# A change to a kernel

A Trainium2 kernel in raw Bass. Each change is traced through the code before it is run; then its result is given, and at the end why.

## The inputs

From the reference program:

~~~python
D_MODEL = 1024
BATCH = 1
SEQ = 1024
DEPTH = 1
MIX_WIDTH = D_MODEL
ATTN_WIDTH = MIX_WIDTH // 2
RET_WIDTH = MIX_WIDTH - ATTN_WIDTH
HEAD_DIM = 64
N_Q_HEADS = ATTN_WIDTH // HEAD_DIM
N_KV_HEADS = 2
GQA_GROUP = N_Q_HEADS // N_KV_HEADS
WINDOW = 128
BLOCK = 128
RET_HEADS = 4
RET_DK = RET_WIDTH // RET_HEADS
RET_DV = RET_WIDTH // RET_HEADS
CHUNK = 128
D_FF = 4 * D_MODEL
EPS = 1e-6
NEG_INF = -1e30
IN_SPLITS = (ATTN_WIDTH, N_KV_HEADS * HEAD_DIM, N_KV_HEADS * HEAD_DIM, RET_HEADS * RET_DK, RET_HEADS * RET_DK, RET_HEADS * RET_DV, RET_WIDTH)
IN_WIDTH = ATTN_WIDTH + 2 * N_KV_HEADS * HEAD_DIM + 2 * RET_HEADS * RET_DK + RET_HEADS * RET_DV + RET_WIDTH
kernel_name = 'hybrid_swa_sink_retention_adaln_block'
_drawn_inputs = setup_inputs
def setup_inputs(seed: int = 0) -> dict:
    key = jax.random.key(seed)
    ks = jax.random.split(key, 14)
    f32 = jnp.float32
    def normal(k, shape, scale):
        return jax.random.normal(k, shape, f32) * scale
    return {
        'x': normal(ks[0], (BATCH, SEQ, D_MODEL), 1.0),
        'c': normal(ks[1], (BATCH, D_MODEL), 1.0),
        'norm1_g': 1.0 + normal(ks[2], (DEPTH, D_MODEL), 0.05),
        'norm2_g': 1.0 + normal(ks[3], (DEPTH, D_MODEL), 0.05),
        'w_ada': normal(ks[4], (DEPTH, D_MODEL, 6 * D_MODEL), 0.5 * D_MODEL ** -0.5),
        'b_ada': normal(ks[5], (DEPTH, 6 * D_MODEL), 0.02),
        'w_in': normal(ks[6], (DEPTH, D_MODEL, IN_WIDTH), D_MODEL ** -0.5),
        'q_norm_g': 1.0 + normal(ks[7], (DEPTH, HEAD_DIM), 0.05),
        'k_norm_g': 1.0 + normal(ks[8], (DEPTH, HEAD_DIM), 0.05),
        'sinks': normal(ks[9], (DEPTH, N_Q_HEADS), 0.5),
        'ret_norm_g': 1.0 + normal(ks[10], (DEPTH, RET_WIDTH), 0.05),
        'w_out': normal(ks[11], (DEPTH, MIX_WIDTH, D_MODEL), MIX_WIDTH ** -0.5),
        'w_mlp1': normal(ks[12], (DEPTH, D_MODEL, D_FF), D_MODEL ** -0.5),
        'w_mlp2': normal(ks[13], (DEPTH, D_FF, D_MODEL), D_FF ** -0.5),
    }
def setup_inputs(seed=0):
    import zlib
    import numpy as np
    out = dict(_drawn_inputs(seed))
    spreads = {}
    factors = {'norm1_g': 3.787,
     'q_norm_g': 8.0,
     'k_norm_g': 8.0,
     'sinks': 200.0,
     'ret_norm_g': 7.364,
     'norm2_g': 8.0}
    for name, (base, spread) in spreads.items():
        noise = np.random.default_rng([zlib.crc32(name.encode()), seed]).standard_normal(out[name].shape)
        drawn = base * np.exp(spread * noise) if base else spread * noise
        out[name] = __import__('jax').numpy.asarray(drawn.astype(out[name].dtype))
    for name, factor in factors.items():
        out[name] = (out[name] * factor).astype(out[name].dtype)
    return out
~~~

## The kernel

This version passes the check below. Parts that the changes do not touch are left out, as marked.

~~~python
from contextlib import ExitStack
import concourse.bass as bass
from concourse import mybir
F32 = mybir.dt.float32
F32R = mybir.dt.float32r
ALU = mybir.AluOpType
ACT = mybir.ActivationFunctionType
AX_X = mybir.AxisListType.X
P = 128
D = 1024
S = 1024
KT = D // P
NB = S // P
HALF = 512
HEAD = 64
NQ, NKV = 8, 2
# ... lines 17 to 21 left out
TK, TV, TQ, RQ, RK, RG, RV = 0, 1, 2, 6, 10, 14, 18
N_PROJ = IN_W // P
N_OUT = D // P
XS = 4
QUARTERS = 4
HK = KT // 2
# ... lines 28 to 33 left out
C_ID, C_BLK, C_DIST, C_DEC, C_QDEC, C_KDEC = 0, 128, 256, 512, 1024, 1536
C_CHUNK = 1540
C_SLOPE = 1544
C_W = 1552
V_C, V_BADA, V_N1, V_N2, V_RET, V_QG, V_KG, V_ROWS = 0, 8, 56, 64, 72, 76, 77, 78
# ... lines 39 to 55 left out
def hybrid_layer(nc, x, c, norm1_g, norm2_g, w_ada, b_ada, w_in, q_norm_g, k_norm_g, sinks,
                 ret_norm_g, w_out, w_mlp1, w_mlp2, consts, x_spill, out):
    ctx = ExitStack()
    with ctx:
        KB = 1024
        BASE = 16512
        ACTS, REG, WTS, TMP = BASE, BASE + 64 * KB, BASE + 160 * KB, BASE + 184 * KB
        def at(name, shape, off, dt=F32):
# ... lines 64 to 70 stand in the diff
        hid_lo = at("hid_lo", [KT, S], REG + 64 * KB, F32R)
        w_raw = at("w_raw", [2, KT, P], WTS)
        w_hi = at("w_hi", [2, KT, P], WTS + 8 * KB, F32R)
        w_lo = at("w_lo", [2, KT, P], WTS + 16 * KB, F32R)
        cst = at("cst", [C_W], TMP)
        small = {}
        o = TMP + C_W * 4
        for name, *shape in (("vec", V_ROWS), ("ct", KT), ("ada", 6 * KT), ("a1", KT), ("a2", KT), ("qg8", 1), ("eps", 1),
# ... lines 79 to 83 left out
        vec, ct, ada, a1, a2, qg8, eps, ss, sd8, rs8, sink, nsink = (
            small[k] for k in ("vec", "ct", "ada", "a1", "a2", "qg8", "eps", "ss", "sd8", "rs8", "sink", "nsink"))
        sdn, rqn = small["sdn"], small["rqn"]
        mx, nm, es, ex, den, rd, bn, mv, rsd, rri, nmr = (
            small[k] for k in ("mx", "nm", "es", "ex", "den", "rd", "bn", "mv", "rsd", "rri", "nmr"))
        TMPB = o
        assert TMPB + 16 * KB <= 229368, TMPB + 16 * KB - 229368
# ... lines 91 to 102 stand in the diff
        pr = [at("pr0", [GQA, 2 * P], TMPB), at("pr1", [GQA, 2 * P], TMPB + 4 * KB)]
        prt = at("prt", [2, NKV, GQA * P], TMPB + 8 * KB)
        vnat = at("vnat", [NB, P], REG + (8 + 4 * TV) * KB)
        kdn = at("kdn", [RH, P], TMPB)
        rvn = at("rvn", [RH, P], TMPB + 2 * KB)
        inn = at("inn", [RH, P], TMPB + 4 * KB)
        inn0 = at("inn0", [RH, P], ACTS + 62 * KB)
        qd = at("qd", [RH, P], TMPB + 6 * KB)
# ... lines 111 to 125 left out
        ps = ctx.enter_context(nc.psum_tensor("ps", [P, 8, HALF], F32))
        ident = cst[:, C_ID:C_ID + P]
# ... lines 128 to 130 left out
        HALVES = [slice(0, HALF), slice(HALF, S)]
        def flat(ap):
            return ap.rearrange("p a b -> p (a b)")
        def bank_pair(slot):
            return flat(ps[:, 2 * slot:2 * slot + 2, :])
        def tile_of(tensor, m):
            return flat(tensor[:, bass.ds(m, 1), :])
        def tokens(n):
            return slice(n * P, (n + 1) * P)
        def sem(name):
            return ctx.enter_context(nc.semaphore(name))
# ... lines 142 to 148 stand in the diff
        s_last = sem("last_tile_stored")
        s_back = [sem(f"x_back_{m}") for m in range(KT)]
        s_whi, s_wlo = sem("w_hi_ready"), sem("w_lo_ready")
        s_mmp, s_mma, s_mmb, s_mmm = (sem(n) for n in ("proj_done", "out_a_done", "out_b_done", "mlp_done"))
# ... lines 153 to 162 stand in the diff
        s_qsq, s_sdn, s_rqn = sem("q_sums"), sem("q_sd"), sem("q_rms_inverse")
        s_gate, s_last0 = sem("ret_gate_ready"), sem("last_proj_first_half_done")
        s_vtr, s_vn = sem("v_transposed"), sem("v_natural")
        s_sc, s_add, s_nm, s_exp, s_pn = (sem("scores_done"), sem("scores_biased"), sem("neg_max_ready"),
                                          sem("exp_done"), sem("probs_ready"))
        s_pt, s_pe, s_pv, s_ao = (sem("probs_transposed"), sem("probs_t_ready"), sem("attention_done"),
                                  sem("attention_stored"))
        s_ahi, s_amix = sem("attention_hi"), sem("attention_split")
        s_rt, s_rvn, s_kdn = sem("ret_kv_transposed"), sem("ret_v_natural"), sem("ret_k_natural")
# ... lines 172 to 182 left out
        def wait(eng, s, v):
            if not isinstance(v, int) or v > 0:
                eng.wait_ge(s, v)
        def wait_used(eng, t, mlp=False):
# ... lines 187 to 190 left out
            elif t >= 0:
                eng.wait_ge(s_mmp, t + 1)
        def n_loads(t):
            return 2 if TQ <= t < TQ + GQA or T_A <= t < T_B else 1
        def loaded(t):
            return 16 * sum(n_loads(v) for v in range(t % 2, t + 1, 2))
        def k_tiles(t):
            return HK if isinstance(t, int) and T_A <= t < T_M else KT
        def pairs(eng, t0, n, step):
            assert t0 >= T_M and t0 + 2 * n < N_TILES
# ... lines 201 to 207 stand in the diff
        ADA_TURN = {KT * (j + 1) // ADA_OPS + 1: j for j in range(4)}
        assert max(ADA_TURN) < RV and NU == N_PROJ - T_ATT
        OUT_A = [(0, 0), (1, 0), (0, 1), (1, 1)] + [(m, half) for m in range(2, N_OUT) for half in range(2)]
        NORM2_UNITS = {N_OUT + 2: 1, N_OUT + 3: 2, N_OUT + 4: 1, N_OUT + 5: 1, N_OUT + 6: 1, N_OUT + 7: 2}
        assert sum(NORM2_UNITS.values()) == KT
        @block.sync
# ... lines 214 to 231 stand in the diff
            w_out_r = w_out[0][NQ * HEAD:, :].rearrange("(k p) n -> p k n", p=P)
            w1_k = w_mlp1[0].rearrange("(k p) n -> p k n", p=P)
# ... lines 234 to 239 stand in the diff
                    for g in range(NKV):
                        col = (t - TQ) * HEAD
                        sp.dma_start(w_raw[:, t % 2, :, g * HEAD:(g + 1) * HEAD],
                                     w_in_q[:, :, g, col:col + HEAD]).then_inc(s_raw[t % 2], 16)
                elif t < N_PROJ:
# ... lines 245 to 247 left out
                elif t < T_B:
                    for g in range(NKV):
                        sp.dma_start(w_raw[g * HEAD:(g + 1) * HEAD, t % 2, 0:HK, :],
                                     w_out_q[g][:, :, tokens(t - T_A)]).then_inc(s_raw[t % 2], 16)
# ... lines 252 to 257 stand in the diff
                                   (T_M + (q * 2 + 1) * KT, w2_k[:, q, :, :])):
                    with sp.Fori(0, KT // 2) as i:
                        for s in range(2):
                            sp.wait_ge(s_wlo, i * 2 + (first + s - 1))
                            load(s, src[:, :, bass.ds(i * 2 * P + s * P, P)])
            for half in range(2):
                sp.wait_ge(s_ost, KT + half)
                blocks = slice(half * NB // 2, (half + 1) * NB // 2)
                sp.dma_start(out_t[:, blocks, tokens(KT - 1)], ost[1][:, blocks, :]).then_inc(s_last, 16)
            sp.wait_ge(s_last, 32)
        @block.gpsimd
        def _(pool):
            pool.dma_start(vrow[V_BADA:V_BADA + 48, :], b_ada.rearrange("l (t p) -> (l t) p", p=P)).then_inc(s_vrow, 16)
            pool.dma_start(vrow[V_N1:V_N1 + KT, :], norm1_g.rearrange("l (t p) -> (l t) p", p=P)).then_inc(s_vrow, 16)
            pool.dma_start(vrow[V_N2:V_N2 + KT, :], norm2_g.rearrange("l (t p) -> (l t) p", p=P)).then_inc(s_vrow, 16)
            pool.dma_start(vrow[V_RET:V_RET + RH, :], ret_norm_g.rearrange("l (t p) -> (l t) p", p=P)).then_inc(s_vrow, 16)
            for row, g in ((V_QG, q_norm_g), (V_KG, k_norm_g)):
                for half in range(2):
                    pool.dma_start(vrow[row:row + 1, half * HEAD:(half + 1) * HEAD], g).then_inc(s_vrow, 16)
            pool.dma_start(sink[:, :], sinks[0].partition_broadcast(P)).then_inc(s_sink, 16)
            pool.wait_ge(s_vec, 1)
            pool.tensor_scalar(qg8[:, :], vec[:, V_QG:V_QG + 1], HEAD ** -0.5, vec[:, V_KG:V_KG + 1], ALU.mult,
# ... lines 280 to 302 stand in the diff
                load_ada2(u)
                if 2 <= u < KT + 2:
                    pool.dma_start(x_spill[u - 2], xt[:, u - 2, :]).then_inc(s_spill, 16)
# ... lines 306 to 308 left out
            pool.wait_ge(s_acc, ACC1 + 4 * KT)
# ... lines 310 to 344 left out
        def _(pe):
            def passes(bank, wh, wl, hi, lo, first, last):
                pe.matmul(bank, wh, hi, start=first, stop=False)
                pe.matmul(bank, wh, lo, start=False, stop=False)
                return pe.matmul(bank, wl, hi, start=False, stop=last)
            def chain(bank, slot, hi, lo, cols, ks, koff=0, before=None, wh=w_hi, wl=w_lo):
                for k in range(ks):
                    if before is not None:
                        before(k)
                    mm = passes(bank, wh[:, slot, k, :], wl[:, slot, k, :], hi[:, koff + k, cols], lo[:, koff + k, cols],
                                k == 0, k == ks - 1)
                return mm
            def both_tiles(half, part_there, lag=0, done=None):
                for step in range(KT + lag):
                    for s, k in ((0, step), (1, step - lag)):
                        if not 0 <= k < KT:
                            continue
                        if s == 0:
                            part_there(half * KT + k)
                        mm = passes(ps[:, 2 * s + half, :], w_hi[:, s, k, :], w_lo[:, s, k, :], act_hi[:, k, HALVES[half]],
                                    act_lo[:, k, HALVES[half]], k == 0, k == KT - 1)
                        if done is not None and k == KT - 1:
# ... lines 367 to 401 stand in the diff
                    pe.matmul(ps[:, 4 + half, :], blk, sqb[:, half, :], start=True, stop=True).then_inc(s_qss, 1)
            def q_sums(t):
                p = t - TQ
                pe.wait_ge(s_sdq, 1)
                pe.wait_ge(s_sqb, 2 * p + 4)
                for n in range(NB):
                    mm = pe.matmul(ps[:, 4, (p * NB + n) * NKV:(p * NB + n + 1) * NKV], sqb[:, n // HK, tokens(n % HK)],
                                   blk2, start=True, stop=True)
                mm.then_inc(s_qsq, 1)
            def turn_v():
                pe.wait_ge(s_evp, TV + 1)
                for n in range(NB):
                    tr = pe.transpose(ps[:, 6 + n // 4, (n % 4) * P:(n % 4 + 1) * P], proj[:, TV, tokens(n)], ident)
                tr.then_inc(s_vtr, 1)
            def scores(n):
                lo = 0 if n else P
                if n == 0:
                    pe.wait_ge(s_qn, 2)
# ... lines 420 to 426 stand in the diff
                    for g in range(NKV):
                        rows = slice(g * HEAD, (g + 1) * HEAD)
                        mm = pe.matmul(ps[:, 4 + 2 * g + p // 2, (p % 2) * 256 + lo:(p % 2) * 256 + 256],
                                       proj[rows, TQ + p, tokens(n)],
                                       proj[rows, TK, (n - 1) * P + lo:(n + 1) * P], start=True, stop=True)
# ... lines 432 to 438 stand in the diff
                            tr = pe.transpose(ps[:, 4 + 2 * b + g, tokens(p)], pr[g][:, p, b * P:(b + 1) * P], ident)
                tr.then_inc(s_pt, 1)
            def attend(n):
                pe.wait_ge(s_pe, n + 1)
                for b in ((0, 1) if n else (1,)):
                    for g in range(NKV):
# ... lines 445 to 466 stand in the diff
                pe.wait_ge(s_evp, t - 1)
                for half in range(2):
# ... lines 469 to 474 stand in the diff
                            j = ADA_TURN[t]
                            pe.wait_ge(s_acc, ACC1 + KT * (j + 1))
                            pe.wait_ge(s_vn, 1)
                            wait(pe, s_add, u + 1)
                            ada_turn(j, 6)
                        if (half, k) == (0, 4) and u >= 2 and u % 2 == 0:
                            probs_turn(u // 2 - 1)
                        if (half, k) == (1, 0) and u >= 2 and u % 2 == 0:
                            attend(u // 2 - 1)
                        if (half, k) == (1, 4) and u >= 0 and u % 2 == 0:
                            scores(u // 2)
                        if (t, half, k) == (N_PROJ - 1, 1, 7):
                            probs_turn(NB - 1)
                    mm = chain(ps[:, 2 * slot + half, :], slot, act_hi, act_lo, HALVES[half], KT, 0, before)
# ... lines 489 to 491 left out
            def ret_in(n):
# ... lines 493 to 496 left out
                for h in range(RH):
                    tr = pe.transpose(ps[:, 3, tokens(h)], proj[:, RV + h, tokens(n)], ident)
# ... lines 499 to 502 left out
                for h in range(RH):
                    mm = pe.matmul(ps[:, 4, tokens(h)], proj[:, RK + h, tokens(n)], proj[:, RQ + h, tokens(n)],
                                   start=True, stop=True)
                mm.then_inc(s_in, 1)
            def ret_kv(n):
# ... lines 508 to 510 left out
                for h in range(RH):
                    mm = pe.matmul(ps[:, 6, tokens(h)], kdn[:, h, :], rvn[:, h, :], start=True, stop=True)
# ... lines 513 to 538 left out
                def before(k):
                    if m == 0:
                        pe.wait_ge(s_amix, half * HK + k + 1)
# ... lines 542 to 578 left out
                def before(k):
                    if (b, k) == (N_OUT + 1, 1):
                        x1_sums(0)
# ... lines 582 to 612 left out
            def turn(m, halves=(0, 1), evacuated=0):
                pe.wait_ge(s_evm, m + (N_TILES - KT - T_M + 1 + evacuated))
                wait(pe, s_ost, m)
                for half in halves:
                    for n in range(NB // 2):
                        tr = pe.transpose(ps[:, 4 + half, tokens(n)], fin[:, tokens(half * NB // 2 + n)], ident)
# ... lines 619 to 629 left out
            def before(k):
                if k == 0:
                    turn(KT - 2)
                if k == 5:
                    turn(KT - 1, (0,))
# ... lines 635 to 637 left out
        def _(act):
            def split_hi(t, slot, count, mlp=False):
                ks = k_tiles(t)
                act.wait_ge(s_raw[slot], count)
                if isinstance(t, int) and T_B <= t < T_M:
                    act.activation(wo_hi[:, t - T_B, :, :], w_raw[:, slot, 0:ks, :], ACT.Copy).then_inc(s_whi, 1)
                    return
                wait_used(act, t - 2, mlp)
                act.activation(w_hi[:, slot, 0:ks, :], w_raw[:, slot, 0:ks, :], ACT.Copy).then_inc(s_whi, 1)
# ... lines 647 to 677 stand in the diff
                    act.activation(sdq[:, half, :], ps[:, 4 + half, :], ACT.Sqrt, bias=eps[:, :],
                                   scale=1.0 / HEAD).then_inc(s_sdq, 1)
            def q_sd():
                act.wait_ge(s_qsq, GQA)
                act.activation(sdn[:, :, :].rearrange("p n (g q) -> p q n g", g=NKV),
                               ps[:, 4, 0:NB * NQ].rearrange("p (q n g) -> p q n g", q=GQA, n=NB), ACT.Sqrt, bias=eps[:, :],
                               scale=1.0 / HEAD).then_inc(s_sdn, 1)
# ... lines 685 to 692 left out
            def exps(u):
# ... lines 694 to 697 left out
                for p in range(GQA):
                    h = i * GQA + p
                    act.activation(pr[i][:, p, lo:], pr[i][:, p, lo:], ACT.Exp, bias=nm[:, i, p:p + 1],
                                   scale=rqn[:, n, h:h + 1], accum_out=den[:, i, p:p + 1])
# ... lines 702 to 708 left out
            def attn_store(n):
                act.wait_ge(s_pv, n + 1)
                act.activation(proj[:, TQ:TQ + GQA, tokens(n)], ps[:, 7, :].rearrange("p (k n) -> p k n", k=GQA),
                               ACT.Copy).then_inc(s_ao, 1)
            def attn_hi(half):
                for k in range(HK):
                    act.wait_ge(s_ao, (half + 1) * NB // 2)
                    act.activation(act_hi[:, k, HALVES[half]], proj[:, TQ + k, HALVES[half]], ACT.Copy).then_inc(s_ahi, 1)
            for t in range(N_PROJ):
# ... lines 718 to 724 stand in the diff
                if t == TV + 2:
                    act.wait_ge(s_vtr, 1)
                    act.activation(flat(vnat[:, :, :]), flat(ps[:, 6:8, :]), ACT.Copy).then_inc(s_vn, 1)
# ... lines 728 to 730 left out
                if u >= 2 and u % 2 == 0:
                    probs_copy(u // 2 - 1)
                    attn_store(u // 2 - 1)
# ... lines 734 to 740 stand in the diff
                act.wait_ge(s_mmp, t + 1)
                act.activation(proj[:, t, :], bank_pair(t % 2), ACT.Silu if RG <= t < RV else ACT.Copy).then_inc(s_evp, 1)
                if t < T_ATT and t != TV:
                    squares(t)
            def ret_v(n):
                act.wait_ge(s_rt, n + 1)
                wait(act, s_o, n)
                wait(act, s_kv, n)
# ... lines 749 to 752 left out
            def ret_norm(n):
# ... lines 754 to 757 left out
                for h in range(RH):
                    on = act.activation(onr[:, h, :], ps[:, 5, tokens(h)], ACT.Identity,
                                        bias=nmr[:, h:h + 1], scale=rri[:, h:h + 1])
# ... lines 761 to 849 left out
        def _(dve):
            own = [0]
            def link(ins):
                own[0] += 1
                ins.then_inc(s_dve, 1)
                dve.wait_ge(s_dve, own[0])
            def split_lo(t, slot):
                ks = k_tiles(t)
                dve.wait_ge(s_whi, t + 1)
                if isinstance(t, int) and T_B <= t < T_M:
                    m = t - T_B
                    dve.tensor_tensor(wo_lo[:, m, :, :], w_raw[:, slot, 0:ks, :], wo_hi[:, m, :, :].bitcast(F32),
                                      ALU.subtract).then_inc(s_wlo, 1)
                    return
                dve.tensor_tensor(w_lo[:, slot, 0:ks, :], w_raw[:, slot, 0:ks, :], w_hi[:, slot, 0:ks, :].bitcast(F32),
                                  ALU.subtract).then_inc(s_wlo, 1)
# ... lines 866 to 871 stand in the diff
                    dve.tensor_scalar(j, row, ct[:, 0:1], None, ALU.mult).then_inc(s_acc, 1)
# ... lines 873 to 893 stand in the diff
                dve.tensor_reduce(dst, ps[:, bank:bank + 2, :].rearrange("p b (m r) -> p (b m) r", r=P), AX_X,
                                  ALU.add).then_inc(s_adar, 1)
                dve.wait_ge(s_adar, turned)
                bias = vec[:, V_BADA + j * KT:V_BADA + (j + 1) * KT]
                if j in (1, 4):
                    gain, a = (V_N1, a1) if j == 1 else (V_N2, a2)
                    link(dve.scalar_tensor_tensor(out=dst, in0=dst, scalar=1.0, in1=bias, op0=ALU.add, op1=ALU.add))
                    link(dve.tensor_tensor(a[:, :], dst, vec[:, gain:gain + KT], ALU.mult))
# ... lines 902 to 924 stand in the diff
                    dve.reciprocal(riq[:, half, :], sdq[:, half, :]).then_inc(s_riq, 1)
                    dve.wait_ge(s_riq, half + 1)
                    dve.scalar_tensor_tensor(out=proj[:, TK, HALVES[half]], in0=proj[:, TK, HALVES[half]], scalar=qg8[:, 0:1],
                                             in1=riq[:, half, :], op0=ALU.mult, op1=ALU.mult).then_inc(s_qn, 1)
            def q_inverse():
                dve.wait_ge(s_sdn, 1)
                dve.reciprocal(flat(rqn[:, :, :]), flat(sdn[:, :, :])).then_inc(s_rqn, 1)
# ... lines 932 to 954 left out
            def normalise(u):
# ... lines 956 to 959 left out
                for p in range(GQA):
                    pn = dve.tensor_scalar(pr[i][:, p, lo:], pr[i][:, p, lo:], rd[:, i, p:p + 1], None, ALU.mult)
                pn.then_inc(s_pn, 1)
            def attn_lo(half):
                for k in range(HK):
                    dve.wait_ge(s_ahi, half * HK + k + 1)
                    dve.tensor_tensor(act_lo[:, k, HALVES[half]], proj[:, TQ + k, HALVES[half]],
# ... lines 967 to 973 stand in the diff
                a = ADA_OPS * (t - 1)
                if u >= 2 and u % 2 == 0:
# ... lines 976 to 984 stand in the diff
                    ada_step2(a + 1)
                if t == T_ATT:
# ... lines 987 to 993 stand in the diff
            normalise(NU - 2)
            normalise(NU - 1)
            attn_lo(0)
            split_next(T_A)
            def ret_k(n):
                dve.wait_ge(s_rt, n + 1)
                wait(dve, s_kv, n)
# ... lines 1001 to 1192 left out
~~~

## The check

Each version is built for the chip and then run in the instruction-level simulator with its race detector on. The run must end, and the outputs must be finite and agree with the reference within bounds. A version can fail by a data race, a semaphore race, a deadlock, NaN or inf, wrong values, a read of memory that it has not written, or a refusal by the build. The simulator fills memory that was never written with NaN and refuses most reads of bytes that still belong to an earlier tile.

## Change 1, to the kernel above

~~~diff
--- before.py
+++ after.py
@@ -64,7 +64,6 @@
             return nc.alloc_sbuf_tensor_at(name, [P] + shape, dt, offset=off)
         act_hi = at("act_hi", [KT, S], ACTS, F32R)
         act_lo = at("act_lo", [KT, S], ACTS + 32 * KB, F32R)
-        hn = at("hn", [KT, S], ACTS + 32 * KB)
         proj = at("proj", [N_PROJ, S], REG + 8 * KB)
         x1t = at("x1t", [KT, S], REG)
         hid_hi = at("hid_hi", [KT, S], REG + 32 * KB, F32R)
@@ -91,12 +90,18 @@
         xin = at("xin", [XS, D], REG)
         xt = at("xt", [KT, S], REG + 44 * KB)
         acc = at("acc", [4 * D], REG + 80 * KB)
-        wada1 = [at(f"wada1_{k}", [2 * D], off) for k, off in enumerate(
-            [REG + (4 * XS + 8 * i) * KB for i in range(3)] + [REG + 88 * KB] + [ACTS + 8 * i * KB for i in range(4)])]
+        ADA_ROWS = [ACTS + 16 * KB, ACTS + 24 * KB, ACTS + 48 * KB, ACTS + 56 * KB, REG + 16 * KB, REG + 24 * KB, REG + 32 * KB,
+                    REG + 8 * KB]
+        ada_rows = [at(f"ada_rows{k}", [KT, 2, P], off) for k, off in enumerate(ADA_ROWS)]
         wada2 = at("wada2", [2, D], REG)
         diag = at("diag", [NB, P], TMPB)
         sqj = at("sqj", [2, D], TMPB + 4 * KB)
+        ht1 = at("ht1", [2, S], TMPB + 4 * KB)
         vrow = at("vrow", [P], TMPB + 12 * KB)
+        one = at("one", [P], TMPB + 12 * KB + 512)
+        cmat = at("cmat", [KT, 32], TMPB + 13 * KB)
+        asb = at("asb", [2, 2 * P], TMPB + 14 * KB)
+        rbc = at("rbc", [S], REG + 40 * KB)
         sqb = at("sqb", [2, HALF], TMPB)
         sdq = at("sdq", [2, HALF], TMPB + 4 * KB)
         riq = at("riq", [2, HALF], TMPB + 8 * KB)
@@ -142,7 +147,7 @@
         s_cst, s_vrow, s_sink = sem("consts_loaded"), sem("vectors_loaded"), sem("sinks_loaded")
         s_c, s_id = sem("c_loaded"), sem("identity_loaded")
         s_xin = [sem(f"x_loaded_{n}") for n in range(NB)]
-        s_wada1 = [sem(f"w_ada1_loaded_{k}") for k in range(KT + 1)]
+        s_rows = [sem(f"ada_rows_loaded_{k}") for k in range(KT)]
         s_wada2 = [sem(f"w_ada2_loaded_{i}") for i in range(2)]
         s_raw = [sem("raw_loaded_0"), sem("raw_loaded_1")]
         s_spill, s_out = sem("x_spilled"), [sem("out_stored_0"), sem("out_stored_1")]
@@ -153,10 +158,11 @@
         s_evp, s_eva, s_evb, s_evm = (sem(n) for n in ("proj_stored", "out_a_added", "out_b_added", "mlp_evacuated"))
         s_vt, s_vec, s_ct = sem("vectors_transposed"), sem("vectors_ready"), sem("c_act_ready")
         s_xtp, s_xt, s_ssq, s_sd = sem("x_transposed"), sem("xt_ready"), sem("x_squares"), sem("x_sd")
-        s_diag, s_hnp = sem("diag_ready"), sem("x_scaled_transposed")
+        s_diag, s_rbp, s_rbc = sem("diag_ready"), sem("rms_inverse_spread"), sem("rms_inverse_copied")
         s_acc, s_adat, s_adar = sem("ada_partial_done"), sem("ada_turned"), sem("ada_banks_read")
-        s_hn, s_v1, s_hi1, s_act1, s_act1p = (sem("x_over_rms"), sem("modulated"), sem("modulated_hi"),
-                                              sem("modulated_lo_by_vector"), sem("modulated_lo_by_pool"))
+        s_cmat, s_adap, s_asb, s_col, s_a1 = (sem("c_columns_ready"), sem("ada_sums_done"), sem("ada_sums_copied"),
+                                              sem("ada_columns_done"), sem("modulation_ready"))
+        s_t1, s_hi1, s_act1 = sem("x_scaled"), sem("modulated_hi"), sem("modulated_lo")
         s_dve = sem("vector_step")
         s_sqb, s_qss, s_sdq, s_riq, s_qn = (sem("qk_squares"), sem("qk_sums"), sem("qk_sd"), sem("qk_rms_inverse"),
                                             sem("qk_normed"))
@@ -201,7 +207,7 @@
             with eng.Fori(0, n) as i:
                 for s in range(2):
                     step(i * 2 + (t0 + s), s, i * 16 + loaded(t0 + s + 1))
-        ACC1 = KT + 1
+        ACC1 = 0
         NU = NB * NKV
         T_ATT = TQ + GQA
         ADA_OPS = 2
@@ -214,18 +220,11 @@
         def _(sp):
             sp.dma_start(vrow[V_C:V_C + KT, :], c.rearrange("b (t p) -> (b t) p", p=P)).then_inc(s_c, 16)
             sp.dma_start(cst[:, 0:C_BLK], consts[:, 0:C_BLK]).then_inc(s_id, 16)
-            for k in range(KT):
-                for n in range(2 * k, min(2 * k + 2, NB)):
-                    if n >= XS:
-                        sp.wait_ge(s_hnp, n - XS + 1)
-                        sp.wait_ge(s_xtp, n - XS + 1)
-                        sp.wait_ge(s_ssq, n - XS + 1)
-                    sp.dma_start(xin[:, n % XS, :], x[0, n * P:(n + 1) * P, :]).then_inc(s_xin[n], 16)
-                if k < KT - 1:
-                    sp.dma_start(wada1[k][:, :], w_ada[0, k * P:(k + 1) * P, 0:2 * D]).then_inc(s_wada1[k], 16)
-            for j in (1, 0):
-                sp.dma_start(wada1[KT - 1][:, j * D:(j + 1) * D],
-                             w_ada[0, (KT - 1) * P:KT * P, j * D:(j + 1) * D]).then_inc(s_wada1[KT - j], 16)
+            for n in range(NB):
+                if n >= XS:
+                    sp.wait_ge(s_xtp, n - XS + 1)
+                    sp.wait_ge(s_ssq, n - XS + 1)
+                sp.dma_start(xin[:, n % XS, :], x[0, n * P:(n + 1) * P, :]).then_inc(s_xin[n], 16)
             w_in_k = w_in[0].rearrange("(k p) n -> p k n", p=P)
             w_in_q = w_in[0][:, 0:NQ * HEAD].rearrange("(k p) (g n) -> p k g n", p=P, g=NKV)
             w_out_q = w_out[0][0:NQ * HEAD, :].rearrange("(g k d) n -> g d k n", g=NKV, k=GQA)
@@ -234,6 +233,11 @@
             w2_k = w_mlp2[0].rearrange("(q k p) n -> p q k n", p=P, q=QUARTERS)
             def load(slot, src, ks=KT):
                 sp.dma_start(w_raw[:, slot, 0:ks, :], src).then_inc(s_raw[slot], 16)
+            w_ada_k = w_ada[0].rearrange("(b p) n -> p b n", p=P)
+            def load_rows(k):
+                for j in range(2):
+                    sp.dma_start(ada_rows[k][:, :, j, :], w_ada_k[:, :, j * D + k * P:j * D + (k + 1) * P]).then_inc(s_rows[k], 16)
+            load_rows(0)
             for t in range(T_M):
                 wait(sp, s_wlo, t - 1)
                 if TQ <= t < TQ + GQA:
@@ -252,6 +256,11 @@
                 else:
                     load(t % 2, w_out_r[:, :, tokens(t - T_B)], HK)
                 if t == 1:
+                    for k in range(1, KT - 1):
+                        load_rows(k)
+                    sp.wait_ge(s_xtp, NB)
+                    sp.wait_ge(s_ssq, NB)
+                    load_rows(KT - 1)
                     sp.dma_start(cst[:, C_BLK:], consts[:, C_BLK:]).then_inc(s_cst, 16)
             for q in range(QUARTERS):
                 for first, src in ((T_M + q * 2 * KT, w1_k[:, :, q * D:(q + 1) * D]),
@@ -280,23 +289,15 @@
                                ALU.mult).then_inc(s_vec, 1)
             pool.wait_ge(s_sink, 16)
             pool.tensor_scalar(nsink[:, :], sink[:, :], -1.0, None, ALU.mult).then_inc(s_vec, 1)
-            for t in range(2):
-                pool.wait_ge(s_whi, t + 1)
-                pool.tensor_tensor(w_lo[:, t, :, :], w_raw[:, t, :, :], w_hi[:, t, :, :].bitcast(F32),
-                                   ALU.subtract).then_inc(s_wlo, 1)
-            for u in range(3, 2 * KT, 4):
-                half, k = divmod(u, KT)
-                cols = HALVES[half]
-                pool.wait_ge(s_hi1, u + 1)
-                pool.tensor_tensor(act_lo[:, k, cols], hn[:, k, cols], act_hi[:, k, cols].bitcast(F32),
-                                   ALU.subtract).then_inc(s_act1p, 1)
+            pool.wait_ge(s_whi, 1)
+            pool.tensor_tensor(w_lo[:, 0, :, :], w_raw[:, 0, :, :], w_hi[:, 0, :, :].bitcast(F32), ALU.subtract).then_inc(s_wlo, 1)
             def load_ada2(u):
                 j, k = divmod(u, KT)
                 if u >= 2:
                     pool.wait_ge(s_acc, ACC1 + u - 1)
                 pool.dma_start(wada2[:, u % 2, :],
                                w_ada[0, k * P:(k + 1) * P, (2 + j) * D:(3 + j) * D]).then_inc(s_wada2[u % 2], 16)
-            pool.wait_ge(s_hnp, NB)
+            pool.wait_ge(s_adap, KT)
             pool.wait_ge(s_ssq, NB)
             pool.wait_ge(s_xt, NB)
             for u in range(4 * KT):
@@ -367,35 +368,47 @@
                             mm.then_inc(done, 1)
             pe.wait_ge(s_c, 16)
             pe.wait_ge(s_id, 16)
-            pe.transpose(ps[:, 6, 0:KT], vrow[V_C:V_C + KT, :], cst[0:KT, C_ID:C_ID + KT]).then_inc(s_vt, 1)
-            for n in range(NB + 1):
-                if n < NB:
-                    pe.wait_ge(s_xin[n], 16)
-                    wait(pe, s_xt, n - 1)
-                    for k in range(KT):
-                        tr = pe.transpose(ps[:, 2 * (n % 2) + k // 4, tokens(k % 4)], xin[:, n % XS, tokens(k)], ident)
-                    tr.then_inc(s_xtp, 1)
-                if n:
-                    pe.wait_ge(s_diag, n)
-                    wait(pe, s_hn, n - 2)
-                    if n == 2:
-                        pe.wait_ge(s_ct, 1)
-                    for k in range(KT):
-                        mm = pe.matmul(ps[:, 4 + 2 * ((n - 1) % 2) + k // 4, tokens(k % 4)],
-                                       xin[:, (n - 1) % XS, tokens(k)], diag[:, n - 1, :], start=True, stop=True)
-                    mm.then_inc(s_hnp, 1)
+            pe.transpose(ps[:, 4, 0:KT], vrow[V_C:V_C + KT, :], cst[0:KT, C_ID:C_ID + KT]).then_inc(s_vt, 1)
+            def rms_spread(half):
+                pe.wait_ge(s_diag, half + 1)
+                pe.matmul(ps[:, 6 + half, :], one[:, :], flat(diag[:, half * HK:(half + 1) * HK, :]), start=True,
+                          stop=True).then_inc(s_rbp, 1)
+            for n in range(NB):
+                pe.wait_ge(s_xin[n], 16)
+                wait(pe, s_xt, n - 1)
+                for k in range(KT):
+                    tr = pe.transpose(ps[:, 2 * (n % 2) + k // 4, tokens(k % 4)], xin[:, n % XS, tokens(k)], ident)
+                tr.then_inc(s_xtp, 1)
+                if n == 5:
+                    rms_spread(0)
             pe.wait_ge(s_vrow, 16 * 8)
-            pe.wait_ge(s_hn, NB)
-            pe.transpose(ps[:, 7, 0:V_ROWS], vrow[0:V_ROWS, :], cst[0:V_ROWS, C_ID:C_ID + V_ROWS]).then_inc(s_vt, 1)
+            pe.transpose(ps[:, 5, 0:V_ROWS], vrow[0:V_ROWS, :], cst[0:V_ROWS, C_ID:C_ID + V_ROWS]).then_inc(s_vt, 1)
+            rms_spread(1)
+            def ada_sums(k):
+                pe.wait_ge(s_rows[k], 32)
+                if k == 0:
+                    pe.wait_ge(s_cmat, 1)
+                if k == 1:
+                    pe.wait_ge(s_vec, 1)
+                wait(pe, s_asb, k - 1)
+                for r in range(KT):
+                    g = r % 4
+                    mm = pe.matmul(ps[32 * g:32 * (g + 1), 4 + k % 2, 0:2 * P], cmat[:, r, :], flat(ada_rows[k][:, r, :, :]),
+                                   start=(r < 4), stop=(r >= 4))
+                mm.then_inc(s_adap, 1)
+            def ada_columns(k):
+                pe.wait_ge(s_asb, k + 1)
+                if k < 2:
+                    pe.wait_ge(s_rbc, k + 1)
+                wait(pe, s_a1, 3 * (k - 1))
+                for j in range(2):
+                    mm = pe.matmul(ps[:, 6 + k % 2, j:j + 1], asb[:, k % 2, j * P:(j + 1) * P], one[:, 0:1], start=True, stop=True)
+                mm.then_inc(s_col, 1)
             def ada_turn(j, bank):
                 for m in range(KT):
                     tr = pe.transpose(ps[:, bank + m // 4, tokens(m % 4)],
                                       acc[:, j * D + m * P:j * D + (m + 1) * P], ident)
                 tr.then_inc(s_adat, 1)
-            pe.wait_ge(s_xt, NB)
-            for i, j in enumerate((1, 0)):
-                pe.wait_ge(s_acc, KT + i)
-                ada_turn(j, 2 * j)
             def k_sums():
                 for half in range(2):
                     pe.wait_ge(s_sqb, half + 1)
@@ -420,7 +433,7 @@
                     pe.wait_ge(s_sdq, 2)
                     pe.wait_ge(s_sdn, 1)
                     pe.wait_ge(s_vn, 1)
-                pe.wait_ge(s_adar, 2 + sum(T_ATT + 2 * n > t for t in ADA_TURN))
+                wait(pe, s_adar, sum(T_ATT + 2 * n > t for t in ADA_TURN))
                 for p in range(GQA):
                     if p == 2:
                         wait(pe, s_ao, n)
@@ -432,7 +445,7 @@
                 mm.then_inc(s_sc, 1)
             def probs_turn(n):
                 pe.wait_ge(s_pn, 2 * n + 2)
-                pe.wait_ge(s_adar, 2 + sum(T_ATT + 2 * n + 2 > t for t in ADA_TURN))
+                pe.wait_ge(s_adar, sum(T_ATT + 2 * n + 2 > t for t in ADA_TURN))
                 for b in ((0, 1) if n else (1,)):
                     for g in range(NKV):
                         for p in range(GQA):
@@ -445,22 +458,31 @@
                         mm = pe.matmul(ps[g * HEAD:(g + 1) * HEAD, 7, :], vnat[:, n - 1 + b, g * HEAD:(g + 1) * HEAD],
                                        prt[:, b, g, :], start=(b == 0 or n == 0), stop=(b == 1))
                 mm.then_inc(s_pv, 1)
-            pe.wait_ge(s_wlo, 2)
-            pe.wait_ge(s_adar, 2)
-            def unit_there(un):
-                if un % 4 == 3:
-                    pe.wait_ge(s_act1p, un // 4 + 1)
-                else:
-                    pe.wait_ge(s_act1, un - un // 4 + 1)
-            both_tiles(0, unit_there)
-            for t in range(2):
-                def before(k):
+            ada_sums(0)
+            ada_columns(0)
+            pe.wait_ge(s_xt, NB)
+            for k in range(KT):
+                for t in range(2):
+                    if k == 0:
+                        pe.wait_ge(s_wlo, t + 1)
+                    for half in range(2):
+                        pe.wait_ge(s_act1, 2 * k + half + 1)
+                        mm = passes(ps[:, 2 * t + half, :], w_hi[:, t, k, :], w_lo[:, t, k, :], act_hi[:, k, HALVES[half]],
+                                    act_lo[:, k, HALVES[half]], k == 0, k == KT - 1)
+                    if k == KT - 1:
+                        mm.then_inc(s_mmp, 1)
                     if t == 0:
-                        unit_there(KT + k)
-                    if (t, k) == (1, 7):
-                        pe.wait_ge(s_cst, 16)
-                        k_sums()
-                chain(ps[:, 2 * t + 1, :], t, act_hi, act_lo, HALVES[1], KT, 0, before).then_inc(s_mmp, 1)
+                        if k == 0:
+                            ada_sums(1)
+                        elif k + 2 < KT:
+                            ada_sums(k + 2)
+                    else:
+                        if k == 0:
+                            ada_columns(1)
+                            ada_sums(2)
+                            ada_columns(2)
+                        elif k + 2 < KT:
+                            ada_columns(k + 2)
             for t in range(2, N_PROJ):
                 slot, u = t % 2, t - T_ATT
                 pe.wait_ge(s_wlo, t + 1)
@@ -469,6 +491,9 @@
                     def before(k):
                         if (half, k) == (0, 4) and TQ < t <= T_ATT:
                             q_sums(t - 1)
+                        if (t, half, k) == (2, 0, 5):
+                            pe.wait_ge(s_cst, 16)
+                            k_sums()
                         if (half, k) == (0, 5) and t == TV + 2:
                             turn_v()
                         if (half, k) == (1, 4) and t in ADA_TURN:
@@ -647,31 +672,47 @@
             def split_next(t):
                 split_hi(t + 1, (t + 1) % 2, loaded(t + 1))
             act.wait_ge(s_vt, 1)
-            act.activation(ct[:, :], ps[:, 6, 0:KT], ACT.Silu).then_inc(s_ct, 1)
+            act.activation(ct[:, :], ps[:, 4, 0:KT], ACT.Silu).then_inc(s_ct, 1)
             act.wait_ge(s_dve, 1)
-            for n in range(NB + 1):
-                if n < NB:
-                    act.wait_ge(s_xin[n], 16)
-                    wait(act, s_ssq, n - 1)
-                    act.activation(sqj[:, n % 2, :], xin[:, n % XS, :], ACT.Square,
-                                   accum_out=ss[:, n:n + 1]).then_inc(s_ssq, 1)
-                    act.wait_ge(s_ssq, n + 1)
-                    act.activation(sd8[:, n:n + 1], ss[:, n:n + 1], ACT.Sqrt, bias=eps[:, :], scale=1.0 / D).then_inc(s_sd, 1)
-                    act.wait_ge(s_xtp, n + 1)
-                    act.activation(xt[:, :, tokens(n)], bank_pair(n % 2).rearrange("p (k n) -> p k n", k=KT),
-                                   ACT.Copy).then_inc(s_xt, 1)
-                if n:
-                    act.wait_ge(s_hnp, n)
-                    act.activation(hn[:, :, tokens(n - 1)],
-                                   bank_pair(2 + (n - 1) % 2).rearrange("p (k n) -> p k n", k=KT), ACT.Copy).then_inc(s_hn, 1)
+            def rms_sd(half):
+                act.wait_ge(s_ssq, (half + 1) * HK)
+                act.activation(sd8[:, half * HK:(half + 1) * HK], ss[:, half * HK:(half + 1) * HK], ACT.Sqrt, bias=eps[:, :],
+                               scale=1.0 / D).then_inc(s_sd, 1)
+            def rms_copy(half):
+                act.wait_ge(s_rbp, half + 1)
+                act.activation(rbc[:, HALVES[half]], ps[:, 6 + half, :], ACT.Copy).then_inc(s_rbc, 1)
+            def ada_copy(k):
+                act.wait_ge(s_adap, k + 1)
+                wait(act, s_col, k - 1)
+                act.activation(asb[:, k % 2, :], ps[:, 4 + k % 2, 0:2 * P], ACT.Copy).then_inc(s_asb, 1)
+            def modulated_hi(k):
+                for half in range(2):
+                    act.wait_ge(s_t1, 2 * k + half + 1)
+                    act.activation(act_hi[:, k, HALVES[half]], ht1[:, k % 2, HALVES[half]], ACT.Identity,
+                                   bias=ada[:, k:k + 1]).then_inc(s_hi1, 1)
+            for n in range(NB):
+                act.wait_ge(s_xin[n], 16)
+                wait(act, s_ssq, n - 1)
+                act.activation(sqj[:, n % 2, :], xin[:, n % XS, :], ACT.Square, accum_out=ss[:, n:n + 1]).then_inc(s_ssq, 1)
+                if n == HK - 1:
+                    rms_sd(0)
+                if n == NB - 2:
+                    rms_copy(0)
+            rms_sd(1)
             act.wait_ge(s_vt, 2)
-            act.activation(vec[:, :], ps[:, 7, 0:V_ROWS], ACT.Copy).then_inc(s_vec, 1)
+            act.activation(vec[:, :], ps[:, 5, 0:V_ROWS], ACT.Copy).then_inc(s_vec, 1)
+            rms_copy(1)
+            ada_copy(0)
             split_next(-1)
+            modulated_hi(0)
             split_next(0)
-            for u in range(2 * KT):
-                half, k = divmod(u, KT)
-                act.wait_ge(s_v1, u + 1)
-                act.activation(act_hi[:, k, HALVES[half]], hn[:, k, HALVES[half]], ACT.Copy).then_inc(s_hi1, 1)
+            ada_copy(1)
+            modulated_hi(1)
+            ada_copy(2)
+            for k in range(1, KT - 1):
+                modulated_hi(k + 1)
+                if k + 2 < KT:
+                    ada_copy(k + 2)
             def k_sd():
                 for half in range(2):
                     act.wait_ge(s_qss, half + 1)
@@ -718,7 +759,7 @@
                 u = t - T_ATT
                 if t:
                     split_next(t)
-                if t == TK + 1:
+                if t == 2:
                     k_sd()
                 if t == T_ATT:
                     q_sd()
@@ -734,7 +775,7 @@
                 if t == 9:
                     act.wait_ge(s_spill, 16 * KT)
                 if t == RV:
-                    act.wait_ge(s_adat, 6)
+                    act.wait_ge(s_adat, 4)
                 if t == N_PROJ - 1:
                     act.wait_ge(s_last0, 1)
                     attn_hi(0)
@@ -866,6 +907,8 @@
             def split_next(t):
                 split_lo(t + 1, (t + 1) % 2)
             link(dve.memset(eps[:, :], EPS))
+            link(dve.memset(one[:, :], 1.0))
+            link(dve.memset(flat(cmat[:, :, :]), 0.0))
             def ada_step(j, k, row, s_row, u):
                 dve.wait_ge(s_row, u)
                 if k == 0:
@@ -873,21 +916,21 @@
                 else:
                     dve.scalar_tensor_tensor(out=j, in0=row, scalar=ct[:, k:k + 1], in1=j,
                                              op0=ALU.mult, op1=ALU.add).then_inc(s_acc, 1)
-            def rms_diag(n):
-                dve.wait_ge(s_sd, n + 1)
-                link(dve.reciprocal(rs8[:, n:n + 1], sd8[:, n:n + 1]))
-                dve.tensor_scalar(diag[:, n, :], ident, rs8[:, n:n + 1], None, ALU.mult).then_inc(s_diag, 1)
+            def rms_diag(half):
+                rows = slice(half * HK, (half + 1) * HK)
+                dve.wait_ge(s_sd, half + 1)
+                link(dve.reciprocal(rs8[:, rows], sd8[:, rows]))
+                dve.tensor_tensor(diag[:, rows, :], ident.unsqueeze(1).broadcast_to([P, HK, P]),
+                                  rs8[:, rows].unsqueeze(2).broadcast_to([P, HK, P]), ALU.mult).then_inc(s_diag, 1)
             dve.wait_ge(s_id, 16)
             dve.wait_ge(s_ct, 1)
-            for k in range(KT):
-                for n in range(2 * k, min(2 * k + 2, NB)):
-                    rms_diag(n)
-                wait(dve, s_acc, k)
-                if k < KT - 1:
-                    ada_step(acc[:, 0:2 * D], k, wada1[k][:, :], s_wada1[k], 16)
-                else:
-                    ada_step(acc[:, D:2 * D], k, wada1[k][:, D:2 * D], s_wada1[k], 16)
-                    ada_step(acc[:, 0:D], k, wada1[k][:, 0:D], s_wada1[k + 1], 16)
+            dve.tensor_copy(cmat[:, :, 0:1], ct[:, :].unsqueeze(2)).then_inc(s_cmat, 1)
+            for n in range(NB):
+                dve.wait_ge(s_xtp, n + 1)
+                dve.tensor_copy(xt[:, :, tokens(n)], bank_pair(n % 2).rearrange("p (k n) -> p k n", k=KT)).then_inc(s_xt, 1)
+                if n == HK:
+                    rms_diag(0)
+            rms_diag(1)
             def ada_vector(j, bank, turned):
                 dst = ada[:, j * KT:(j + 1) * KT]
                 dve.wait_ge(s_adat, turned)
@@ -902,23 +945,36 @@
                 else:
                     link(dve.tensor_tensor(dst, dst, bias, ALU.add))
             dve.wait_ge(s_vec, 3)
-            ada_vector(1, 2, 1)
-            ada_vector(0, 0, 2)
-            def low1(u):
-                half, k = divmod(u, KT)
-                if u % 4 == 3:
-                    return
-                dve.wait_ge(s_hi1, u + 1)
-                dve.tensor_tensor(act_lo[:, k, HALVES[half]], hn[:, k, HALVES[half]],
-                                  act_hi[:, k, HALVES[half]].bitcast(F32), ALU.subtract).then_inc(s_act1, 1)
-            dve.wait_ge(s_hn, NB)
-            for u in range(2 * KT):
-                half, k = divmod(u, KT)
-                dve.tensor_scalar(hn[:, k, HALVES[half]], hn[:, k, HALVES[half]], a1[:, k:k + 1], ada[:, k:k + 1],
-                                  ALU.mult, ALU.add).then_inc(s_v1, 1)
-                if u:
-                    low1(u - 1)
-            low1(2 * KT - 1)
+            def modulation(k):
+                shift, scale = ada[:, k:k + 1], ada[:, KT + k:KT + k + 1]
+                dve.wait_ge(s_col, k + 1)
+                dve.scalar_tensor_tensor(out=scale, in0=ps[:, 6 + k % 2, 1:2], scalar=1.0,
+                                         in1=vec[:, V_BADA + KT + k:V_BADA + KT + k + 1], op0=ALU.add,
+                                         op1=ALU.add).then_inc(s_a1, 1)
+                dve.tensor_tensor(shift, ps[:, 6 + k % 2, 0:1], vec[:, V_BADA + k:V_BADA + k + 1], ALU.add).then_inc(s_a1, 1)
+                dve.wait_ge(s_a1, 3 * k + 1)
+                dve.tensor_tensor(a1[:, k:k + 1], scale, vec[:, V_N1 + k:V_N1 + k + 1], ALU.mult).then_inc(s_a1, 1)
+                dve.wait_ge(s_a1, 3 * k + 3)
+            def scaled(k):
+                for half in range(2):
+                    if k == 0:
+                        dve.wait_ge(s_rbc, half + 1)
+                    wait(dve, s_act1, 2 * (k - 2) + half + 1)
+                    dve.scalar_tensor_tensor(out=ht1[:, k % 2, HALVES[half]], in0=xt[:, k, HALVES[half]], scalar=a1[:, k:k + 1],
+                                             in1=rbc[:, HALVES[half]], op0=ALU.mult, op1=ALU.mult).then_inc(s_t1, 1)
+            def modulated_lo(k):
+                for half in range(2):
+                    dve.wait_ge(s_hi1, 2 * k + half + 1)
+                    dve.scalar_tensor_tensor(out=act_lo[:, k, HALVES[half]], in0=ht1[:, k % 2, HALVES[half]],
+                                             scalar=ada[:, k:k + 1], in1=act_hi[:, k, HALVES[half]].bitcast(F32),
+                                             op0=ALU.add, op1=ALU.subtract).then_inc(s_act1, 1)
+            dve.wait_ge(s_xt, NB)
+            for k in range(KT):
+                modulation(k)
+                scaled(k)
+                modulated_lo(k)
+                if k == 0:
+                    split_next(0)
             def k_norm():
                 for half in range(2):
                     dve.wait_ge(s_sdq, half + 1)
@@ -967,7 +1023,7 @@
                                       act_hi[:, k, HALVES[half]].bitcast(F32), ALU.subtract).then_inc(s_amix, 1)
             def ada_step2(a):
                 j, k = divmod(a, KT)
-                dve.wait_ge(s_acc, ACC1 + a)
+                wait(dve, s_acc, ACC1 + a)
                 ada_step(acc[:, j * D:(j + 1) * D], k, wada2[:, a % 2, :], s_wada2[a % 2], 16 * (a // 2 + 1))
             for t in range(N_PROJ):
                 u = t - T_ATT
@@ -976,9 +1032,8 @@
                     normalise(u - 2)
                     normalise(u - 1)
                 if t:
-                    dve.wait_ge(s_wlo, 2)
                     split_next(t)
-                if t == TK + 1:
+                if t == 2:
                     k_norm()
                 if 0 <= a < 4 * KT:
                     ada_step2(a)
@@ -987,7 +1042,7 @@
                     q_inverse()
                 if t in ADA_TURN:
                     j = 2 + ADA_TURN[t]
-                    ada_vector(j, 6, j + 1)
+                    ada_vector(j, 6, j - 1)
                 if u >= 0 and u % 2 == 0:
                     bias_max(u)
                     bias_max(u + 1)
~~~

### Trace

1. Hunks in order.
- `hn` goes. `wada1` becomes eight `ada_rows` tiles of 8 KB. New: `ht1` (over `sqj`), `one`, `cmat`, `asb`, `rbc`.
- `s_wada1` becomes `s_rows`. `s_hnp`, `s_hn`, `s_v1`, `s_act1p` go; `s_rbp`, `s_rbc`, `s_cmat`, `s_adap`, `s_asb`, `s_col`, `s_a1`, `s_t1` come. `ACC1` becomes 0.
- Sync: plain x loads, `load_rows`.
- Pool: splits only tile 0, no `act_lo` share, waits `s_adap`.
- TensorE: x transposes (banks 0-3), `rms_spread` (6, 7), `ada_sums` (4, 5), `ada_columns` (6, 7), interleaved projections 0 and 1, `k_sums` moved to t=2.
- ScalarE: squares, `rms_copy`, `ada_copy`, `modulated_hi`; `k_sd` at t=2.
- VectorE: `xt` copies, `rms_diag` by halves, `modulation`, `scaled`, `modulated_lo`, `split_next(0)`; `dve.wait_ge(s_wlo, 2)` is removed from the t loop.

2. Memory. `vrow` is TMPB+12K..12.5K, `one` to 13K, `cmat` (8·32·4 = 1024 B) to 14K, `asb` (2·256·4 = 2048 B) to 16K, exactly the asserted region. `rbc` is REG+40..44K, below `xt` at 44K. `ada_rows7` is REG+8..16K, xin slots 2 and 3; `load_rows(KT - 1)` follows `sp.wait_ge(s_xtp, NB)` and `sp.wait_ge(s_ssq, NB)`, so all xin readers are done.

3. Do `act_hi` and `act_lo` overwrite live rows? `act_hi[4]` lies at ACTS+16K, over `ada_rows0`; ScalarE has passed `act.wait_ge(s_adap, k + 1)` for k=0 by then. `act_hi[6]` covers rows1, and `ada_copy(1)` is earlier. `act_lo[4]` covers rows2; VectorE reaches it after `s_col` 5, hence after sums 2. `act_lo[6]` covers rows3, after `s_col` 7. Ordered. `proj[0]` covers rows7, written after `s_mmp` 1, behind `ada_copy(7)`.

4. `ht1` over `sqj`: `s_rbc` 1 comes at n=6, before the Square of n=7, so could `scaled(0)` collide with it? `modulation(0)` first waits `s_col` 1, which needs `s_asb` 1, and `ada_copy(0)` follows `rms_sd(1)` with its wait for `s_ssq` 8. All squares have finished. Slot reuse in `scaled(2)` waits `s_act1` 1, then 2, and `modulated_lo` itself waited for ScalarE's read through `s_hi1`.

5. Norm arithmetic. `diag[p,b,j]` = ident[p,j]·rs8[p,b]; ones transposed times that gives rs8[j,b] at token 128b+j on every partition, as `rbc` needs. `one` was set through `link` before any `s_diag`. The result x·a1·rbc + shift, then minus `act_hi`, is the old formula.

6. `ada_sums`: r=0..3 start in quadrants 0, 32, 64, 96; r=4..7 accumulate in the same quadrants. The Trainium skill's PSUM page says a first matmul clears the has_written bits of its bank in the quadrants that it writes, so the four groups do not clear one another. With M=32 each group fills its quadrant. Only column 0 of `cmat` is nonzero, so row 32g holds a partial sum and `ada_columns` adds the rows. Column 0 is shift and column 1 scale, matching `modulation`.

7. Banks. `ct` in bank 4 is read before `s_cmat`; `vec` in bank 5 before `s_vec` 1, awaited at k=1. `ada_columns` 0 and 1 wait `s_rbc` 1 and 2; k=2 on bank 6 waits `s_a1` 3, after both reads. Sums k wait `s_asb` k-1, freeing the bank of k-2. Banks 0-3 pass to the projections after `s_xt` 8. `k_sums` on banks 4 and 5 waits `s_sqb`, which ScalarE raises after its last `ada_copy`.

8. Deadlock. TensorE at n=5 waits `s_diag` 1; VectorE issues it after copy n=4, needing `s_sd` 1, given at ScalarE n=3. ScalarE at n=6 waits `s_rbp` 1, which needs x tile 5 only. In the main loop, `ada_columns(1)` needs `ada_copy(1)`, after `modulated_hi(0)` and tile 1's split. `ada_columns(2)` needs `ada_copy(2)`, after `modulated_hi(1)`, which needs `s_col` 2, already issued. Last trip: sums 7 and columns 7 at k=5, `modulated_hi(7)` after. No cycle.

9. Ada counts for the later turns: `s_acc` now starts at 0, and the first turn awaits KT. `ada_vector(j, 6, j - 1)` awaits 1 for j=2. ADA_TURN keys are 5, 9, 13, 17, so `scores(0)` awaits 1 and `s_adat` ends at 4. Consistent.

10. `s_wlo`: who increments? Formerly Pool gave increments 1 and 2, and VectorE's first increment stood behind `dve.wait_ge(s_wlo, 2)`. Now Pool gives tile 0's: `pool.wait_ge(s_whi, 1)`, subtract, `.then_inc(s_wlo, 1)`. VectorE gives tile 1's in `split_next(0)`: `dve.wait_ge(s_whi, t + 1)` with t=1, so `s_whi` 2, subtract, `.then_inc(s_wlo, 1)`. Is Pool's increment ordered before VectorE's?

11. Follow VectorE's prerequisites. `s_whi` 2 comes from ScalarE's `split_next(0)`, which waits raw slot 1 and no tile before it. `s_vec` 3 involves Pool, but its two increments precede Pool's `s_whi` wait. `s_hi1`, `s_col`, `s_rbc` and `s_xt` run through ScalarE, TensorE and VectorE. No printed wait anywhere in that chain covers Pool's subtract, and nothing awaits `s_wlo` before VectorE's increment.

12. Consequence. TensorE at k=0, t=0 does `pe.wait_ge(s_wlo, t + 1)`, value 1, then `s_act1` 1, and reads `w_lo[:, 0, 0, :]`. Before that wait it has passed nothing tied to the subtract. If VectorE's increment lands first, value 1 is met while Pool still writes `w_lo[0]`. Likewise Sync at t=2 waits `s_wlo` 1 and then loads over `w_raw` slot 0, which Pool may still read. The t=1 wait for 2 needs both increments and is sound, but comes too late for these two.

13. Does timing help? Pool starts at `s_whi` 1, while ScalarE still has two `modulated_hi` halves and a 1024-element split before VectorE may start. Pool probably lands first, so values would likely be right in a plain run; the order is nevertheless unenforced, and the race detector is on.

14. Weighing. Memory, banks, counts and arithmetic hold on the printed lines. The one fault is `s_wlo`, raised by Pool and VectorE with no order between them and awaited at 1 as if only Pool could supply it. It is structural on every schedule, and the semaphore wait precedes the data accesses that it would leave unordered. The forecast is a semaphore race, with a data race on `w_lo[0]` or `w_raw` slot 0 as the alternative report.

Verdict before the run: it fails with a semaphore race (chance of passing: 14 in 100).

### Result

The version failed with a semaphore race.

~~~text
SemaphoreRace: DVE (I-5795) increments semaphore 138:w_lo_ready from 1 to 2 and is not ordered after SP (I-176)'s wait for it >= 1, which can be met by Pool (I-492) (incremented it to 1) and also by this update: on hardware the wait may pass after either.
~~~

## Trying a fix

Steps 10 to 12 found it: `w_lo_ready` is `s_wlo`, Pool's I-492 raises it to 1 for tile 0, DVE's I-5795 to 2 through `split_next(0)`, and SP's I-176 waits for 1. VectorE must wait for Pool's count before its own split.

~~~diff
--- before.py
+++ after.py
@@ -975,4 +975,5 @@
                 modulated_lo(k)
                 if k == 0:
+                    dve.wait_ge(s_wlo, 1)
                     split_next(0)
             def k_norm():
~~~

VectorE's increment now follows Pool's, so a wait for 1 can be met by Pool's split alone, which covers both Sync's reload of `w_raw` slot 0 and TensorE's read of `w_lo[0]`. Later increments are VectorE's own. Pool needs only `s_whi` 1, raised before `modulated_hi(0)`, so the new wait closes no cycle. The remaining risk is a fault in the rewritten front end that the race report hid. Chance of passing: 84 in 100.

The patched version passed the check.

The run confirms that ordering VectorE's increment after Pool's is enough for this check; the patched version was not run on a chip. The patch cures the fault and gives up the overlap of VectorE's split of tile 1 with Pool's of tile 0. "Pool needs only `s_whi` 1" is false: `pool.wait_ge(s_vec, 1)` and `pool.wait_ge(s_sink, 16)` come earlier, though VectorE's `dve.wait_ge(s_vec, 3)` has already covered both. "VectorE must wait for Pool's count" is stricter than the rule: an increment ordered after every wait for 1 would also be safe. "Later increments are VectorE's own" cannot be read in full from the print, since the rest of Pool's block and much of VectorE's are left out. The printed lines show no second place to mend.

## Why change 1 failed

An increment that a `>=` wait does not count is safe when it is ordered after the wait or after the increments that the wait counted. The passing kernel let Pool do both tiles, with `dve.wait_ge(s_wlo, 2)` ahead of VectorE's first increment. The fault could also give wrong values on a chip (not run): engines synchronise only through semaphores, by the Trainium skill's architecture overview, so slot 0 could be reloaded while Pool reads it.

The trace in hindsight. Steps 10 to 12 decided it and hold. Step 8 is false in "which needs x tile 5 only": `rms_spread(0)` also waits `s_diag` 1, and TensorE at n=5 waits `s_xt` 4 first; the no-cycle finding survives. Step 13's guess that Pool lands first agrees with the message. The data race named as alternative was not reported, and the repair closes both of its accesses. The patched version's pass also bears out the checks of memory, banks and counts for the simulator. Lines left out did not carry the verdict.

To carry over. When a change moves one of several increments of a shared counting semaphore to another engine, or deletes that engine's wait for the earlier ones, check each `>=` wait for a lower value that the later increment could meet in place of an earlier one: the later increment must be ordered after that wait or after the earlier increments that it counts.
